# A change to a kernel

A Trainium2 kernel in Tile. Each change is traced through the code before it is run; then its result is given, and at the end why.

## The inputs

From the reference program:

~~~python
D_MODEL = 1024
BATCH = 1
SEQ = 1024
DEPTH = 2
POOL_WINDOWS = (2, 4, 8, 16)
POOL_GROUP = D_MODEL // 8
POOL_WIDTH = POOL_GROUP * len(POOL_WINDOWS)
SSM_D_INNER = D_MODEL
SSM_HEAD_DIM = 64
SSM_HEADS = SSM_D_INNER // SSM_HEAD_DIM
SSM_GROUPS = 2
SSM_STATE = 128
SSM_CONV = 4
SSM_CHUNK = 128
SSM_CONV_DIM = SSM_D_INNER + 2 * SSM_GROUPS * SSM_STATE
EVEN_IN = POOL_WIDTH + SSM_D_INNER + SSM_CONV_DIM + SSM_HEADS
EVEN_MIX = POOL_WIDTH + SSM_D_INNER
FOX_HEADS = 8
FOX_HEAD_DIM = 64
FOX_WIDTH = FOX_HEADS * FOX_HEAD_DIM
MLA_HEADS = 8
MLA_NOPE = 64
MLA_ROPE = 32
MLA_V = 64
MLA_Q_RANK = 512
MLA_KV_RANK = 256
ROPE_THETA = 10000.0
ODD_IN = 3 * FOX_WIDTH + FOX_HEADS + MLA_Q_RANK + MLA_KV_RANK + MLA_ROPE
ODD_MIX = FOX_WIDTH + MLA_HEADS * MLA_V
ATTN_BLOCK = 128
D_FF = -(-8 * D_MODEL // (3 * 256)) * 256
DEEPNORM_ALPHA = (2 * DEPTH) ** 0.25
DEEPNORM_BETA = (8 * DEPTH) ** -0.25
N_EVEN = (DEPTH + 1) // 2
N_ODD = DEPTH // 2
LN_EPS = 1e-5
RMS_EPS = 1e-6
~~~

The reference program's inputs, by name, type and shape:

~~~text
x: float32 [1, 1024, 1024]
even_w_in: float32 [1, 1024, 3088]
pool_w: float32 [1, 4, 128, 128]
pool_scale: float32 [1, 512]
conv_w: float32 [1, 4, 1536]
conv_b: float32 [1, 1536]
dt_bias: float32 [1, 16]
a_log: float32 [1, 16]
d_skip: float32 [1, 16]
ssm_norm_w: float32 [1, 1024]
even_w_out: float32 [1, 1536, 1024]
odd_w_in: float32 [1, 1024, 2344]
fgate_b: float32 [1, 8]
q_norm_w: float32 [1, 512]
w_uq: float32 [1, 512, 768]
kv_norm_w: float32 [1, 256]
w_ukv: float32 [1, 256, 1024]
odd_w_out: float32 [1, 1024, 1024]
ffn_w_gate: float32 [2, 1024, 2816]
ffn_w_up: float32 [2, 1024, 2816]
ffn_w_down: float32 [2, 2816, 1024]
ln_mix_g: float32 [2, 1024]
ln_mix_b: float32 [2, 1024]
ln_ffn_g: float32 [2, 1024]
ln_ffn_b: float32 [2, 1024]
~~~

## The kernel

This version passes the check below. Parts that the changes do not touch are left out, as marked.

~~~python
import math
from contextlib import ExitStack
from itertools import islice
import numpy as np
import concourse.bass as bass
import concourse.tile as tile
from concourse import mybir
from concourse._compat import with_exitstack
F32 = mybir.dt.float32
F32R = mybir.dt.float32r
BF16 = mybir.dt.bfloat16
AF = mybir.ActivationFunctionType
ALU = mybir.AluOpType
AX = mybir.AxisListType
PSUM = bass.MemoryType.PSUM
P = 128
T = 1024
D = 1024
KT = D // P
NT = T // P
D_FF = 2816
NFF = D_FF // P
POOL_WINDOWS = (2, 4, 8, 16)
ALPHA = 4.0 ** 0.25
LN_EPS = 1e-5
RMS_EPS = 1e-6
BIG_NEG = -3.0e38
NCH = T // P
V_CONVW, V_CONVB, V_NORMW, V_DSKIP, V_PSCALE, V_QN, V_KVN, V_DTB, V_FGB, V_ALOG, V_LN, V_N = (
    0, 48, 60, 68, 76, 80, 84, 86, 87, 88, 104, 152)
C_ID, C_TRI, C_TMASK, C_SEL, C_CNT, C_N = 0, 128, 256, 384, 416, 480
def run_all(gen):
    for _ in gen:
        pass
def weave(chain, fill, done):
    live = True
    def pull():
        nonlocal live
        if live:
            try:
                next(fill)
            except StopIteration:
                live = False
    for want in chain:
        if isinstance(want, str):
            while want not in done:
                assert live, want
                pull()
        else:
            for _ in range(want):
                pull()
    while live:
        pull()
class Trunk:
    def __init__(self, ctx, tc, ap):
        self.tc = tc
        self.nc = tc.nc
        self.ap = ap
        self.big = ctx.enter_context(tc.tile_pool(name="big", bufs=47))
        self.cst = ctx.enter_context(tc.tile_pool(name="cst", bufs=1))
        self.sm = ctx.enter_context(tc.tile_pool(name="sm", bufs=4))
        self.pp = ctx.enter_context(tc.tile_pool(name="pp", bufs=1, space=PSUM))
        self.uid = 0
        self.turns = {}
        self.pb_tags = ("p0", "p1")
        self.pf_tags = ("p3",)
        self.odd_tags = ((("p0",), ("p1", "p3")),) * 2 + ((("p0", "p1"), ("p3",)),)
        self.one = True
        self.dt_wait = 4
        self.lead_n = 3
        self.lead_at = (3, 7)
        self.u_at = (0, 2, 4)
        self.f_wait = 3
        self.y_from = 4
        self.dve_even = ("s1", "s3", "r1", "r3")
        self.order = "111222333qqqqkk"
        self.dve = "o"
        self.g0_at = (7, 7, 7, 7)
        self.npool = (False, False)
        self.qlp = True
        self.spread = 2
        self.ahead = 1
        self.xlag = 2
        self.tail = (3, 4)
        self.dma_ahead = 2
        self.w_fox = (0, 1, 2, 3)
        self.lag_fox, self.lag_mla = 1, 1
        self.w_lat = (2, 3, 4, 4)
        self.w_mla = (0, 1, 1, 2)
        self.constants()
    def nm(self, s):
        self.uid += 1
        return f"{s}_{self.uid}"
    def slot(self, shape=(P, 1024), dt=F32, name="b"):
        return self.big.tile(list(shape), dt, tag="big", name=self.nm(name))
    def ps(self, tag, bufs):
        return self.pp.tile([P, 1024 if tag == "pa" else 512], F32, tag=tag, name=self.nm(tag), bufs=bufs)
    def pa(self):
        return self.ps("pa", 2)
    def turn(self, tags):
        self.turns[tags] = n = self.turns.get(tags, -1) + 1
        return self.ps(tags[n % len(tags)], 1)
    def pb(self):
        return self.turn(self.pb_tags)
    def pf(self):
        return self.turn(self.pf_tags)
    def pc(self, w):
        return self.ps(("p2", "p3")[w % 2], 1)
    def small(self, shape, tag, dt=F32, bufs=4):
        return self.sm.tile(list(shape), dt, tag=tag, name=self.nm(tag), bufs=bufs)
    def constants(self):
        nc, c = self.nc, self.cst
        self.con = c.tile([P, C_N], F32, name="con")
        nc.gpsimd.dma_start(out=self.con, in_=self.ap["consts"])
        self.vec = c.tile([P, V_N], F32, name="vec")
        nc.gpsimd.dma_start(out=self.vec, in_=self.ap["vecs"])
        self.ident = self.con[:, C_ID:C_ID + P]
        self.tri = self.con[:, C_TRI:C_TRI + P]
        self.cnt = self.con[:, C_CNT:C_CNT + 64]
        self.idb = c.tile([P, P], BF16, name="idb")
        self.mskb = c.tile([P, P], BF16, name="mskb")
        self.zerob = c.tile([P, P], BF16, name="zerob")
        self.ones = c.tile([P, P], F32, name="ones")
        self.sel = c.tile([P, 24], F32R, name="sel")
    def derive(self):
        nc = self.nc
        nc.vector.tensor_copy(out=self.idb, in_=self.ident)
        nc.vector.tensor_scalar(out=self.mskb, in0=self.con[:, C_TMASK:C_TMASK + P],
                                scalar1=BIG_NEG, scalar2=None, op0=ALU.mult)
        nc.vector.memset(self.zerob, 0.0)
        nc.vector.memset(self.ones, 1.0)
        nc.vector.tensor_copy(out=self.sel, in_=self.con[:, C_SEL:C_SEL + 24])
    def hi(self, out, in_, scale=None):
        if scale is None:
            self.nc.scalar.copy(out=out, in_=in_)
        else:
            self.nc.scalar.activation(out=out, in_=in_, func=AF.Copy if isinstance(scale, float) else AF.Identity,
                                      scale=scale)
    def lo(self, out, in_, hi, scale=None, eng=None):
        eng = eng or self.nc.vector
        if scale is None:
            eng.tensor_tensor(out=out, in0=in_, in1=hi.bitcast(F32), op=ALU.subtract)
        else:
            eng.scalar_tensor_tensor(out=out, in0=in_, scalar=scale, in1=hi.bitcast(F32),
                                     op0=ALU.mult, op1=ALU.subtract)
    def split(self, src, scale=None, eng=None, cols=1024, name="s"):
        h = self.slot((P, cols), F32R, name + "h")
        l = self.slot((P, cols), F32R, name + "l")
        self.hi(h, src, scale)
        self.lo(l, src, h, scale, eng)
        return h, l
    def load_raw(self, src, cols=1024, q=None, name="w"):
        raw = self.slot((P, cols), F32, name + "r")
        (q or self.nc.sync).dma_start(out=raw, in_=src)
        return raw
    def weight(self, src, cols=1024, eng=None, q=None, name="w"):
        raw = self.load_raw(src, cols, q, name)
        return self.split(raw, cols=cols, eng=eng, name=name)
    def mm3_y(self, out, pairs):
        n = len(pairs)
        mm = self.nc.tensor.matmul
        for i, (lh, ll, rh, rl) in enumerate(pairs):
            mm(out=out, lhsT=lh, rhs=rh, start=i == 0, stop=False)
            mm(out=out, lhsT=lh, rhs=rl, start=False, stop=False)
            mm(out=out, lhsT=ll, rhs=rh, start=False, stop=i == n - 1)
            if i % 4 == 3 or i == n - 1:
                yield
    def feat(self, w, xT, half, out):
        run_all(self.feat_y(w, xT, half, out))
    def feat_y(self, w, xT, half, out):
        wh, wl = (a.rearrange("p (k f) -> p k f", f=P) for a in w)
        s = slice(half * 512, half * 512 + 512)
        yield from self.mm3_y(out, [(wh[:, k], wl[:, k], xT[k][0][:, s], xT[k][1][:, s]) for k in range(len(xT))])
    def feat2_y(self, w, xT, ps):
        for h in range(2):
            yield from self.feat_y(w, xT, h, ps[:, h * 512:(h + 1) * 512])
    def tok_mm_y(self, t, lhs, ws, ps):
        ts = slice(t * P, (t + 1) * P)
        for h in range(2):
            s = slice(h * 512, h * 512 + 512)
            yield from self.mm3_y(ps[:, s], [(lhs[k][0][:, ts], lhs[k][1][:, ts], ws[k][0][:, s], ws[k][1][:, s])
                                             for k in range(len(lhs))])
    def tok_mm(self, t, lhs, ws):
        ps = self.pa()
        run_all(self.tok_mm_y(t, lhs, ws, ps))
        return ps
    def tok_halves(self, t, lhs, ws):
        ps = self.pa()
        pieces = self.tok_mm_y(t, lhs, ws, ps)
        n = -(-len(lhs) // 4)
        for h in range(2):
            for _ in range(n):
                next(pieces)
            s = slice(h * 512, h * 512 + 512)
            yield ps[:, s], s
    def rsqrt_small(self, v, n, eps, mul=1.0):
        nc = self.nc
        ve = self.small((P, n), f"ve{n}")
        nc.vector.tensor_scalar(out=ve, in0=v, scalar1=mul, scalar2=eps, op0=ALU.mult, op1=ALU.add)
        r = self.small((P, n), f"rs{n}")
        nc.scalar.activation(out=r, in_=ve, func=AF.Sqrt)
        nc.vector.reciprocal(out=r, in_=r)
        t = self.small((P, n), f"rt{n}")
        nc.vector.tensor_tensor(out=t, in0=r, in1=r, op=ALU.mult)
        nc.vector.tensor_tensor(out=t, in0=t, in1=ve, op=ALU.mult)
        nc.vector.tensor_scalar(out=t, in0=t, scalar1=-0.5, scalar2=1.5, op0=ALU.mult, op1=ALU.add)
        nc.vector.tensor_tensor(out=r, in0=r, in1=t, op=ALU.mult)
        return r
    def ln_vecs(self, g, b):
        out = []
        for v in (g, b):
            s = self.slot(name="lnv")
            self.nc.gpsimd.dma_start(out=s, in_=v.partition_broadcast(P))
            out.append(s)
        return out
    def ln_stats(self, acc, evac):
        nc = self.nc
        st = self.small((P, 2, 6), "bnst")
        for c, s in enumerate(evac):
            nc.vector.bn_stats(out=st[:, c, :], in_=acc[:, s])
        mv = self.small((P, 2), "bnmv")
        nc.vector.bn_aggr(out=mv, in_=st)
        return mv, self.rsqrt_small(mv[:, 1:2], 1, LN_EPS)
    def make_xT(self, accs, half, xT, ln):
        nc = self.nc
        s = slice(half * 512, half * 512 + 512)
        for k in range(KT):
            ps = self.pb() if k % 2 else self.pc(k // 2)
            for j in range(4):
                nc.tensor.transpose(out=ps[:, j * P:(j + 1) * P],
                                    in_=accs[half * 4 + j][:, k * P:(k + 1) * P], identity=self.ident)
            raw = self.slot((P, 512), name="xr")
            c = V_LN + 16 * ln + k
            if k % 2:
                nc.vector.tensor_scalar(out=raw, in0=ps, scalar1=self.vec[:, c:c + 1],
                                        scalar2=self.vec[:, c + 8:c + 9], op0=ALU.mult, op1=ALU.add)
            else:
                nc.scalar.activation(out=raw, in_=ps, func=AF.Identity, scale=self.vec[:, c:c + 1],
                                     bias=self.vec[:, c + 8:c + 9])
            self.hi(xT[k][0][:, s], raw)
            self.lo(xT[k][1][:, s], raw, xT[k][0][:, s], eng=nc.gpsimd if k % 2 else nc.vector)
            yield
    def center(self, acc, mv, r):
        nmr = self.small((P, 1), "nmr")
        self.nc.vector.scalar_tensor_tensor(out=nmr, in0=mv[:, 0:1], scalar=-1.0, in1=r, op0=ALU.mult, op1=ALU.mult)
        self.nc.scalar.activation(out=acc, in_=acc, func=AF.Identity, scale=r, bias=nmr)
    def new_xT(self):
        return [(self.slot(dt=F32R, name="xh"), self.slot(dt=F32R, name="xl")) for _ in range(KT)]
    def finish(self, accs, gb, evac, ln=None, store=None, nxt=None):
        nc = self.nc
        if ln is None:
            gb = self.ln_vecs(*gb)
            for t in range(NT):
                acc = accs[t]
                mv, r = self.ln_stats(acc, evac(t))
                if t < NT - 1:
                    self.center(acc, mv, r)
                    nc.gpsimd.tensor_tensor(out=acc, in0=acc, in1=gb[0], op=ALU.mult)
                    nc.vector.tensor_tensor(out=acc, in0=acc, in1=gb[1], op=ALU.add)
                    nc.sync.dma_start(out=store[t * P:(t + 1) * P, :], in_=acc)
                    continue
                nc.vector.scalar_tensor_tensor(out=acc, in0=acc, scalar=mv[:, 0:1], in1=gb[0],
                                               op0=ALU.subtract, op1=ALU.mult)
                for h in range(2):
                    s = slice(h * 512, h * 512 + 512)
                    nc.vector.scalar_tensor_tensor(out=acc[:, s], in0=acc[:, s], scalar=r, in1=gb[1][:, s],
                                                   op0=ALU.mult, op1=ALU.add)
                    nc.sync.dma_start(out=store[t * P:(t + 1) * P, s], in_=acc[:, s])
            return
        self.xT = xT = self.new_xT()
        for t in range(NT):
            acc = accs[t]
            mv, r = self.ln_stats(acc, evac(t))
            if t in (0, 2):
                next(nxt)
            self.center(acc, mv, r)
            if t == 7:
                next(nxt)
            if t % 4 == 3:
                for k, _ in enumerate(self.make_xT(accs, t // 4, xT, ln)):
                    if t == 7 and k in self.lead_at:
                        next(self.lead, None)
        def late():
            v = self.ln_vecs(*gb)
            for t in range(NT):
                nc.vector.tensor_tensor(out=accs[t], in0=accs[t], in1=v[0], op=ALU.mult)
                nc.vector.tensor_tensor(out=accs[t], in0=accs[t], in1=v[1], op=ALU.add)
                if store is not None:
                    nc.sync.dma_start(out=store[t * P:(t + 1) * P, :], in_=accs[t])
                yield 1
        self.late = late
    def ffn(self, l, accs, ln, store, nxt=None):
        nc, ap = self.nc, self.ap
        raw, wgu = {}, {}
        def load(j):
            if j < NFF:
                raw[j] = [self.load_raw(ap["ffn_w_gate"][l, j]), self.load_raw(ap["ffn_w_up"][l, j]),
                          self.load_raw(ap["ffn_w_down"][l, j * P:(j + 1) * P, :])]
        def split_gu(j):
            if j < NFF:
                wgu[j] = [self.split(raw[j][i], eng=nc.gpsimd, name="wgu") for i in range(2)]
        def gu(j):
            h = self.slot(name="h")
            for half in range(2):
                s = slice(half * 512, half * 512 + 512)
                pg = self.pb()
                yield from self.feat_y(wgu[j][0], xT, half, pg)
                nc.scalar.activation(out=h[:, s], in_=pg, func=AF.Silu)
                pu = self.pc(half)
                yield from self.feat_y(wgu[j][1], xT, half, pu)
                nc.vector.tensor_tensor(out=h[:, s], in0=h[:, s], in1=pu, op=ALU.mult)
                if half == 0 and j == 0:
                    yield
            del wgu[j]
# ... lines 315 to 317 left out
        def down(grp, t):
            ps = self.tok_mm(t, [g[0] for g in grp], [g[1] for g in grp])
            if first[0]:
                nc.vector.scalar_tensor_tensor(out=accs[t], in0=accs[t], scalar=ALPHA, in1=ps,
                                               op0=ALU.mult, op1=ALU.add)
            else:
                nc.vector.tensor_tensor(out=accs[t], in0=accs[t], in1=ps, op=ALU.add)
        def last(t):
            for ps, s in self.tok_halves(t, [g[0] for g in pend], [g[1] for g in pend]):
                nc.vector.tensor_tensor(out=accs[t][:, s], in0=accs[t][:, s], in1=ps, op=ALU.add)
                yield s
# ... lines 329 to 340 left out
        for j in range(NFF):
            load(j + 1)
            run_all(gu(j) if j else g)
            h = hs.pop()
            if j == 0:
                run_all(self.late())
            if pend and j < NFF - self.tail[l] + 1:
                for t in range(NT):
                    down(pend, t)
                first[0] = False
                pend = []
            split_gu(j + 1)
            pend.append((self.split(h, name="h"), self.split(raw.pop(j)[2], eng=nc.gpsimd, name="wd")))
        gb = (ap["ln_ffn_g"][l], ap["ln_ffn_b"][l])
        self.finish(accs, gb, last, ln, store, nxt)
    def log1p_exp(self, x, shape, sign):
        nc = self.nc
# ... lines 358 to 367 left out
        nc.vector.scalar_tensor_tensor(out=ab, in0=ab, scalar=1.0, in1=z, op0=ALU.add, op1=ALU.mult)
        nc.vector.tensor_scalar(out=e, in0=x, scalar1=0.0, scalar2=None, op0=ALU.max if sign > 0 else ALU.min)
        nc.vector.scalar_tensor_tensor(out=ab, in0=ab, scalar=2.0 * sign, in1=e, op0=ALU.mult, op1=ALU.add)
        return ab
    def tok_transpose(self, xb, n):
        nc = self.nc
        ps = self.pb()
        for c in range(NCH):
            nc.tensor.transpose(out=ps[:, c * n:(c + 1) * n], in_=xb[:, c * P:(c + 1) * P],
                                identity=self.ident[0:n, 0:n])
        x = self.small((P, NCH * n), "sp_x", bufs=1)
        nc.vector.tensor_copy(out=x, in_=ps[:, 0:NCH * n])
        return x
    def cum_rows(self, da, n, st=None):
        nc = self.nc
        dup = self.slot((P, NCH * (32 + n)), name="dup").rearrange("p (c h) -> p c h", h=32 + n)
        nc.gpsimd.memset(dup, 0.0)
        nc.vector.tensor_copy(out=dup[:, :, 0:n], in_=da)
        nc.vector.tensor_copy(out=dup[:, :, 32:32 + n], in_=da)
# ... lines 387 to 389 left out
        for q in range(2):
            ps = self.pb()
            for c in range(4):
                nc.tensor.matmul(out=ps[0:32 + n, c * P:(c + 1) * P], lhsT=dup[:, 4 * q + c], rhs=self.tri,
# ... lines 394 to 397 left out
            nc.vector.tensor_tensor(out=st[32:32 + n, s], in0=ps[32:32 + n], in1=tmp[32:32 + n, s].bitcast(F32),
                                    op=ALU.subtract)
        return st
    def preload(self, units, i, ws):
        raw, spl = ws
        while len(raw) < min(i + 1 + self.ahead + self.dma_ahead, len(units)):
            u = units[len(raw)]
            raw.append(self.load_raw(u[1], u[2], q=u[4] if len(u) > 4 else None) if u[1] is not None else None)
        while len(spl) < min(i + 1 + self.ahead, len(units)):
            n = len(spl)
            spl.append(self.split(raw[n], cols=units[n][2], eng=self.nc.vector if units[n][0][0] in self.dve or units[n][0] in self.dve_even else
                                  self.nc.gpsimd, name="w") if raw[n] is not None else None)
            raw[n] = None
    def units_y(self, units, done, ws, first=0):
        for i, unit in enumerate(units):
            if i < first:
                continue
            name, body = unit[0], unit[3]
            self.preload(units, i, ws)
            w, ws[1][i] = ws[1][i], None
            yield from body(w)
            done.add(name)
    def even(self, accs, scratch, nxt):
# ... lines 421 to 423 left out
        R = 80
        st = {}
        c3 = lambda a: a.rearrange("p (c l) -> p c l", l=P)
        def dt_evac(ps):
            xb = self.slot(name="xb")[0:16]
            nc.scalar.activation(out=xb, in_=ps[0:16], func=AF.Identity, bias=vec[0:16, V_DTB:V_DTB + 1])
            st["xb"] = xb
        def dt_chain():
            x = self.tok_transpose(st.pop("xb"), 16)
            v3 = lambda a: a.rearrange("p (c h) -> p c h", h=16)
            dt = self.cst.tile([P, P], F32, name="dt")
            sp = self.log1p_exp(x, (P, P), 1)
            nc.vector.tensor_copy(out=dt, in_=sp)
            ea = self.cst.tile([P, 16], F32, name="ea")
# ... lines 438 to 441 left out
            yield self.dt_wait
            ps = self.pb()
            nc.tensor.matmul(out=ps[:, 0:P], lhsT=self.tri, rhs=da, start=True, stop=True)
            nc.tensor.matmul(out=ps[:, P:2 * P], lhsT=self.ones, rhs=da, start=True, stop=True)
            acs = self.cst.tile([P, P], F32, name="acs")
            cdec = self.cst.tile([P, P], F32, name="cdec")
            dec = self.cst.tile([P, P], F32, name="dec")
            nc.vector.tensor_copy(out=acs, in_=ps[:, 0:P])
            nc.scalar.activation(out=cdec, in_=ps[:, P:2 * P], func=AF.Exp)
            nc.vector.tensor_tensor(out=dec, in0=ps[:, P:2 * P], in1=acs, op=ALU.subtract)
            nc.scalar.activation(out=dec, in_=dec, func=AF.Exp)
            st["dt"], st["acs"], st["cdec"], st["dec"] = (v3(a) for a in (dt, acs, cdec, dec))
            st["acr"] = self.cum_rows(v3(da), 16)
        def u_body(g):
            def body(w):
                ps = self.pa()
                yield from self.feat2_y(w, xT, ps)
                u_rest(g, ps)
            return body
# ... lines 461 to 478 left out
            def body(w):
                ps = self.pa()
                yield from self.feat2_y(w, xT, ps)
                y = self.slot(name="cv")
                cw = vec[:, V_CONVW + 4 * ci:V_CONVW + 4 * ci + 4]
                nc.scalar.activation(out=y, in_=ps, func=AF.Identity, scale=cw[:, 3:4],
                                     bias=vec[:, V_CONVB + ci:V_CONVB + ci + 1])
                for sh in (1, 2, 3):
                    nc.vector.scalar_tensor_tensor(out=y[:, sh:], in0=ps[:, :T - sh], scalar=cw[:, 3 - sh:4 - sh],
                                                   in1=y[:, sh:], op0=ALU.mult, op1=ALU.add)
                nc.scalar.activation(out=y, in_=y, func=AF.Silu)
                dst[key] = y
            return body
        def z_body(t):
            def body(w):
                ps = self.pa()
                yield from self.feat2_y(w, xT, ps)
                zt[t] = self.slot(name="z")
                nc.scalar.activation(out=zt[t], in_=ps, func=AF.Silu)
            return body
# ... lines 499 to 510 left out
        def y_split(t):
            return self.split(ys.pop(t), scale=vec[:, V_NORMW + t:V_NORMW + t + 1], name="y")
        s1 = ([], [])
        yl = []
        def s1_body(i):
            def body(w):
                s1[0].append(y_split(i))
                s1[1].append(w)
                return iter(())
            return body
        def s1_mm(t):
            def body(w):
                if t >= self.y_from and 4 + len(yl) in ys:
                    yl.append(y_split(4 + len(yl)))
                ps = self.pa()
                yield from self.tok_mm_y(t, s1[0], s1[1], ps)
                accs.append(self.slot(name="acc"))
                nc.scalar.copy(out=accs[t], in_=ps)
            return body
# ... lines 530 to 532 left out
        def s2_body(i):
            def body(w):
                s2[1].append(w)
                return iter(())
            return body
        units += [(f"r{i}", wo[(8 + i) * P:(9 + i) * P, :], 1024, s2_body(i)) for i in range(4)]
        def first():
# ... lines 540 to 545 left out
            self.preload(units, 0, wpre)
            pss = [self.pa(), self.pa()]
            mm = nc.tensor.matmul
            for k in range(KT):
# ... lines 550 to 560 left out
        def filler():
            first()
            yield from self.units_y(units, done, wpre)
        def bcast(cols, s, w):
            ps = self.pc(w)
            nc.tensor.matmul(out=ps, lhsT=cols, rhs=st["acr"][0:48, s], start=True, stop=True)
            return ps
        def prep_group(g):
            Bt, cbT = c3(self.slot(name="Bt")), c3(self.slot(name="cbT"))
            for q in range(2):
                ps = self.pb()
                ps2 = self.pc(q)
                for c in range(4):
                    cs = slice((q * 4 + c) * P, (q * 4 + c + 1) * P)
# ... lines 575 to 583 left out
        def chain():
# ... lines 585 to 588 left out
            for g in range(2):
# ... lines 590 to 592 left out
                for t in range(4 * g, 4 * g + 4):
# ... lines 594 to 597 left out
                    def xstep(q):
                        ps = self.pb()
                        c4 = slice(4 * q, 4 * q + 4)
                        for c in range(4):
                            nc.tensor.transpose(out=ps[:, c * P:(c + 1) * P],
                                                in_=xs[t][:, (4 * q + c) * P:(4 * q + c + 1) * P], identity=self.ident)
                        nc.vector.tensor_tensor(out=v4(xdt[:, c4]), in0=v4(c3(ps)),
                                                in1=dtk[:, c4, h0:h0 + 2].unsqueeze(3).to_broadcast([P, 4, 2, 64]),
                                                op=ALU.mult)
                        nc.gpsimd.tensor_tensor(out=v4(xe[:, c4]), in0=v4(xdt[:, c4]),
                                                in1=dec[:, c4, h0:h0 + 2].unsqueeze(3)
                                                .to_broadcast([P, 4, 2, 64]), op=ALU.mult)
                    M = []
                    def lstep(e):
                        h = 2 * t + e
                        L = self.slot(name="L")
                        l3 = c3(L)
                        for q in range(2):
                            ps = bcast(self.sel[0:48, h:h + 1].to_broadcast([48, P]),
                                       slice(q * 512, q * 512 + 512), q)
                            nc.vector.tensor_tensor(out=l3[:, q * 4:q * 4 + 4], in0=c3(ps),
                                                    in1=acs[:, q * 4:q * 4 + 4, h:h + 1]
                                                    .to_broadcast([P, 4, P]), op=ALU.subtract)
                        nc.vector.tensor_scalar(out=L, in0=L, scalar1=0.0, scalar2=None, op0=ALU.min)
                        nc.scalar.activation(out=L, in_=L, func=AF.Exp)
                        nc.gpsimd.tensor_tensor(out=l3, in0=l3, in1=cbT, op=ALU.mult)
                        M.append(l3)
                    def sstep(q):
                        ps = self.pb()
                        for c in range(4 * q, min(4 * q + 4, NCH - 1)):
                            nc.tensor.matmul(out=ps[:, (c % 4) * P:(c % 4 + 1) * P], lhsT=Bt[:, c], rhs=xe[:, c],
# ... lines 629 to 648 left out
                    E = self.slot(name="E")
# ... lines 650 to 657 left out
                    for q in range(2):
                        lo = max(1, 4 * q)
                        ps = self.pb()
                        for c in range(lo, 4 * q + 4):
                            nc.tensor.matmul(out=ps[:, (c % 4) * P:(c % 4 + 1) * P], lhsT=H[:, c],
# ... lines 663 to 667 left out
                    for q in range(2):
                        ps = self.pc(q)
                        for c in range(4 * q, 4 * q + 4):
                            for e in range(2):
# ... lines 672 to 675 left out
                        nc.vector.scalar_tensor_tensor(out=y[:, s], in0=y[:, s],
                                                       scalar=vec[:, V_DSKIP + t:V_DSKIP + t + 1], in1=ps,
                                                       op0=ALU.mult, op1=ALU.add)
                    nc.gpsimd.tensor_tensor(out=y[:, P:], in0=y[:, P:], in1=E[:, P:], op=ALU.add)
                    yield f"z{t}"
                    nc.vector.tensor_tensor(out=y, in0=y, in1=zt.pop(t), op=ALU.mult)
                    sq = self.slot(name="sq")
                    nc.scalar.activation(out=sq, in_=y, func=AF.Square)
                    if t == 0:
                        st["ssum"] = sq
                    else:
                        nc.gpsimd.tensor_tensor(out=st["ssum"], in0=st["ssum"], in1=sq, op=ALU.add)
                    ys[t] = y
        weave(chain(), filler(), done)
# ... lines 690 to 693 left out
        def pool_map(g):
# ... lines 695 to 699 left out
            for q in range(2):
                s = slice(q * 512, q * 512 + 512)
                ps = self.pb()
                nc.tensor.matmul(out=ps, lhsT=pw, rhs=df[:, s], start=True, stop=True)
                sc = vec[:, V_PSCALE + g:V_PSCALE + g + 1]
                self.hi(h[:, s], ps, sc)
                self.lo(l[:, s], ps, h[:, s], sc)
            pool_y.append((h, l))
        ps = self.pc(0)
        for t in range(NT):
            nc.tensor.matmul(out=ps[:, 2 * t:2 * t + 2], lhsT=st["ssum"][:, t * P:(t + 1) * P], rhs=self.ones[:, 0:2],
                             start=True, stop=True)
        r = self.rsqrt_small(ps[:, 0:16], 16, RMS_EPS, 1.0 / D)
        for t in range(NT):
            x = self.slot(name="x")
            nc.sync.dma_start(out=x, in_=ap["x"][t * P:(t + 1) * P, :])
            rt = r[:, 2 * t:2 * t + 1]
            nc.scalar.mul(accs[t], accs[t], rt)
            nc.vector.scalar_tensor_tensor(out=accs[t], in0=x, scalar=ALPHA, in1=accs[t], op0=ALU.mult, op1=ALU.add)
            ps = self.tok_mm(t, yl, ws)
            nc.vector.scalar_tensor_tensor(out=accs[t], in0=ps, scalar=rt, in1=accs[t], op0=ALU.mult, op1=ALU.add)
            if t == 0:
                raw = [self.load_raw(wo[k * P:(k + 1) * P, :]) for k in range(4)]
            if t == 3:
                ws2 = [self.split(x, eng=nc.gpsimd, name="wo") for x in raw]
            if 2 <= t < 6:
                pool_map(t - 2)
        ws = ws2
        gb = (ap["ln_mix_g"][0], ap["ln_mix_b"][0])
        def last(t):
            for ps, s in self.tok_halves(t, pool_y, ws):
                nc.vector.tensor_tensor(out=accs[t][:, s], in0=accs[t][:, s], in1=ps, op=ALU.add)
                yield s
        self.finish(accs, gb, last, 0, None, nxt)
    def odd(self, accs, store, spill, nxt):
        nc, ap = self.nc, self.ap
        vec = self.vec
        SC_F = 0.125
        SC_M = 96.0 ** -0.5
        st = {}
        done = set()
        xT = []
        leading = [True]
        solo = [True]
        c3 = lambda a: a.rearrange("p (c l) -> p c l", l=P)
        def halves(w, src, evac):
            both = self.pa() if solo else None
            for h in range(2):
                ps = both[:, h * 512:(h + 1) * 512] if both is not None else self.pf()
                yield from self.feat_y(w, src, h, ps)
                evac(ps, slice(h * 512, h * 512 + 512))
                if h == 0 and leading:
                    yield
        def misc_body(w):
            kra, krb = self.slot(name="kra"), self.slot(name="krb")
            xb = self.slot(name="xb")[0:8]
            def evac(ps, s):
                nc.scalar.activation(out=xb[:, s], in_=ps[0:8], func=AF.Identity, bias=vec[0:8, V_FGB:V_FGB + 1])
                nc.vector.tensor_tensor(out=kra[64:96, s], in0=ps[64:96], in1=rope[64:96, s], op=ALU.mult)
                nc.vector.tensor_tensor(out=krb[64:96, s], in0=ps[96:128], in1=rope[96:128, s], op=ALU.mult)
            yield from halves(w, xT, evac)
            nc.vector.tensor_tensor(out=kra[64:96], in0=kra[64:96], in1=krb[64:96], op=ALU.add)
            nc.vector.tensor_copy(out=krh, in_=kra[64:96])
            self.lo(krl, kra[64:96], krh)
            st["xb"] = xb
        def f_chain():
            x = self.tok_transpose(st.pop("xb"), 8)
            lf = self.log1p_exp(x, (P, 64), -1)
            yield self.f_wait
            ps = self.pb()
            nc.tensor.matmul(out=ps[:, 0:64], lhsT=self.ones, rhs=lf, start=True, stop=True)
            pre = self.small((1, 64), "pre", bufs=1)
            nc.vector.tensor_copy(out=pre, in_=ps[0:1, 0:64])
            for c in range(1, NCH - 1):
                nc.vector.tensor_tensor(out=pre[:, c * 8:(c + 1) * 8], in0=pre[:, c * 8:(c + 1) * 8],
                                        in1=pre[:, (c - 1) * 8:c * 8], op=ALU.add)
            nc.vector.tensor_tensor(out=lf[0:1, 8:64], in0=lf[0:1, 8:64], in1=pre[:, 0:56], op=ALU.add)
            st["fr"] = self.cum_rows(lf.rearrange("p (c h) -> p c h", h=8), 8, mix)
        def v_tiles(dst, vT, rows, nh, tag):
            w = 64 * nh
            per = 512 // w
            for q in range(NT // per):
                ps = self.pb()
                for c in range(per):
                    b = q * per + c
                    nc.tensor.transpose(out=ps[:, c * w:(c + 1) * w], in_=vT[rows, b * P:(b + 1) * P],
                                        identity=self.ident[rows, rows])
                for e in range(nh):
                    src = ps.rearrange("p (c e n) -> p c e n", e=nh, n=64)[:, :, e]
                    d = c3(dst[e])[:, q * per:(q + 1) * per]
                    self.hi(d[:, :, 0:64], src)
                    self.lo(d[:, :, 64:128], src, d[:, :, 0:64])
        def fox_units(p):
            def q_body(w):
                qs = [self.slot(dt=F32R, name="qs") for _ in range(2)]
                def evac(ps, s):
                    rows = [(e, slice(64 * e, 64 * e + 64), slice(64 - 64 * e, 128 - 64 * e)) for e in range(2)]
                    for e, r, o in rows:
                        self.hi(qs[e][r, s], ps[r], SC_F)
                    for e, r, o in rows:
                        self.lo(qs[e][o, s], ps[r], qs[e][r, s], SC_F)
                yield from halves(w, xT, evac)
                st["q", p] = qs
# ... lines 803 to 805 left out
                def evac(ps, s):
                    rows = [(e, slice(64 * e, 64 * e + 64), slice(64 - 64 * e, 128 - 64 * e)) for e in range(2)]
                    for e, r, o in rows:
                        self.hi(kh[e][r, s], ps[r])
                    for e, r, o in rows:
                        self.lo(kl[r, s], ps[r], kh[e][r, s])
                    for e, r, o in rows:
                        nc.vector.tensor_copy(out=kh[e][o, s], in_=kh[e][r, s])
                yield from halves(w, xT, evac)
                st["k", p] = kh, kl
            def v_body(w):
                vT = self.slot(name="vT")
                yield from halves(w, xT, lambda ps, s: nc.scalar.copy(out=vT[:, s], in_=ps))
                vv = [self.slot(dt=F32R, name="vv") for _ in range(2)]
                v_tiles(vv, vT, slice(0, P), 2, "v")
                st["v", p] = vv
# ... lines 822 to 826 left out
        def spread(gen, every):
            for n, _ in enumerate(gen):
                if defer and n % every == 0 and next(defer[0], True):
                    defer.pop(0)
                yield
        def settle():
            while defer:
                run_all(defer.pop(0))
        def latent_units(base, n, wcol, width, out, name):
            raw = []
            lst = {}
            def mk(i):
                def body(w):
                    r = self.slot(name="craw")
                    sq = self.slot(name="sq")
                    def evac(ps, s):
                        nc.vector.tensor_copy(out=r[:, s], in_=ps)
                        nc.scalar.activation(out=sq[:, s], in_=ps, func=AF.Square)
                    yield from halves(w, xT, evac)
                    raw.append(r)
                    if i == 0:
                        lst["ss"] = sq
                    else:
                        nc.gpsimd.tensor_tensor(out=lst["ss"], in0=lst["ss"], in1=sq, op=ALU.add)
                    if i == n - 1:
                        defer.append(norm())
                return body
            def norm():
                ss = lst["ss"]
                ps = self.pb()
                for t in range(NT):
                    nc.tensor.matmul(out=ps[:, 2 * t:2 * t + 2], lhsT=ss[:, t * P:(t + 1) * P], rhs=self.ones[:, 0:2],
                                     start=True, stop=True)
# ... lines 860 to 862 left out
                for q in range(2):
                    ps = self.pb()
                    for c in range(4):
                        t = 4 * q + c
# ... lines 867 to 877 left out
        def mla_units(h):
            def q_body(w):
                qr = self.slot(name="qr")
                qh, ql = self.slot(dt=F32R, name="qh"), self.slot(dt=F32R, name="ql")
                def evac(ps, s):
                    nc.scalar.mul(qr[0:64, s], ps[0:64], SC_M)
                    nc.vector.scalar_tensor_tensor(out=qr[64:128, s], in0=ps[64:128], scalar=SC_M,
                                                   in1=rope[64:128, s], op0=ALU.mult, op1=ALU.mult)
                yield from halves(w, cq, evac)
                self.hi(qh, qr)
                self.lo(ql, qr, qh, eng=nc.gpsimd if self.qlp else nc.vector)
                st["mq", h] = (qh, ql)
            def kv_body(w):
                if h < 3:
                    kbuf.append((self.slot(dt=F32R, name="kh"), self.slot(dt=F32R, name="kl")))
                    for r in (64, 96):
                        nc.gpsimd.dma_start(out=kbuf[h][0][r:r + 32], in_=krh)
                        nc.gpsimd.dma_start(out=kbuf[h][1][r:r + 32], in_=krl)
                while h > 2 and seen[0] < h + 6:
                    yield
                kh, kl = kbuf[h % 3]
                vT = self.slot(name="vT")
                vv = [self.slot(dt=F32R, name="vv")]
                def evac(ps, s):
                    self.hi(kh[0:64, s], ps[0:64])
                    nc.scalar.copy(out=vT[64:128, s], in_=ps[64:128])
                    self.lo(kl[0:64, s], ps[0:64], kh[0:64, s])
# ... lines 905 to 907 left out
            def body(w):
                if h == 0:
                    settle()
                yield from q_body([a[:, 0:512] for a in w])
                yield from kv_body([a[:, 512:768] for a in w])
# ... lines 913 to 917 left out
            pool[str(p)] = fox_units(p)
        for c in self.order:
            units.append(pool[c].pop(0))
        wo = ap["odd_w_out"]
        g0 = ([], [])
        def g0_body(w):
            g0[len(g0[0]) > len(g0[1])].append(w)
            return iter(())
        def g0_mm(t):
            def body(w):
                a = self.slot(name="acc")
                nc.sync.dma_start(out=a, in_=store[t * P:(t + 1) * P, :])
                ts = slice(t * P, (t + 1) * P)
                for h in range(2):
                    s = slice(h * 512, h * 512 + 512)
                    ps = self.pf()
                    yield from self.mm3_y(ps, [(g0[0][k][0][:, ts], g0[0][k][1][:, ts], g0[1][k][0][:, s],
                                                g0[1][k][1][:, s]) for k in range(4)])
                    nc.vector.scalar_tensor_tensor(out=a[:, s], in0=a[:, s], scalar=ALPHA, in1=ps,
                                                   op0=ALU.mult, op1=ALU.add)
                accs.append(a)
            return body
        for h in range(8):
            units += mla_units(h)
            for i in range(4):
                if self.g0_at[i] == h:
                    units += [(f"o{i}", spill[i * P:(i + 1) * P, :], 1024, g0_body, nc.scalar),
                              (f"w{i}", wo[i * P:(i + 1) * P, :], 1024, g0_body)]
        units += [(f"G{t}", None, 0, g0_mm(t)) for t in range(NT)]
        ws = ([], [])
        for i in range(2):
            ws[0].append(self.load_raw(units[i][1]))
        yield
        for i in range(2):
            ws[1].append(self.split(ws[0][i], eng=nc.gpsimd, name="w"))
        yield
        xT.extend(self.xT)
        lead = [units[i][3](ws[1][i]) for i in range(2)]
        def leads():
            for g in lead:
                for _ in range(3):
                    next(g)
                    yield
            leading.clear()
        self.lead = leads()
        for _ in range(self.lead_n):
            next(self.lead)
        yield
        run_all(self.lead)
        late = self.late
        rope = self.slot(name="rope")
        nc.scalar.dma_start(out=rope[64:128], in_=ap["rope"])
        mix = self.slot(dt=F32R, name="mix")
        krh, krl = mix[64:96], mix[96:128]
        def filler():
            self.preload(units, 1, ws)
            for g, u in zip(lead, units):
                yield from g
                done.add(u[0])
            yield from spread(self.units_y(units, done, ws, 2), self.spread)
        def qk(pairs, u):
            out = []
            for i in (2 * u, 2 * u + 1):
                nk = (i + 1) * P
                if i == 2 * u or nk > 512 or not self.one:
                    ps = self.pa()
                else:
                    ps = ps[:, 512:1024]
                if nk <= 512:
                    off, parts = 0, [(0, nk)]
                else:
                    off, parts = 512 - nk // 2, [(0, nk // 2), (nk // 2, nk)]
                S = ps[:, off:off + nk]
                qs = slice(i * P, (i + 1) * P)
                for a, b in parts:
                    for x, (l, r) in enumerate(pairs):
                        nc.tensor.matmul(out=S[:, a:b], lhsT=l[:, qs], rhs=r[:, a:b], start=x == 0,
                                         stop=x == len(pairs) - 1)
                        if x == 0 and b == nk:
                            nc.tensor.matmul(out=S[:, nk - P:nk], lhsT=self.idb, rhs=self.mskb, start=False,
                                             stop=False)
                out.append(S)
            return out
        def softmax(S, nF):
            prob = []
            n = [x.shape[1] for x in S]
            if sum(n) <= 1024:
                t = self.slot(name="prob")
                prs = [t[:, :n[0]], t[:, n[0]:n[0] + n[1]]]
            else:
                prs = [self.slot(name="prob")[:, :x] for x in n]
            l = self.small((P, 2), "l", bufs=6)
            for i, (s, pr) in enumerate(zip(S, prs)):
                nk = n[i]
                nm = self.small((P, 1), "nm", bufs=8)
                if nF is not None:
                    nc.vector.tensor_tensor_reduce(out=pr, in0=s, in1=nF[:, :nk], scale=-1.0, scalar=-BIG_NEG,
                                                   op0=ALU.add, op1=ALU.min, accum_out=nm)
                    nc.scalar.activation(out=pr, in_=pr, func=AF.Exp, bias=nm, scale=-1.0, accum_out=l[:, i:i + 1])
                else:
                    nc.vector.tensor_reduce(out=nm, in_=s, axis=AX.X, op=ALU.max, negate=True)
                    nc.scalar.activation(out=pr, in_=s, func=AF.Exp, bias=nm, accum_out=l[:, i:i + 1])
            nc.vector.reciprocal(out=l, in_=l)
            eng = nc.gpsimd if self.npool[nF is None] else nc.vector
            for i, pr in enumerate(prs):
                eng.tensor_scalar(out=pr, in0=pr, scalar1=l[:, i:i + 1], scalar2=None, op0=ALU.mult)
            return prs
        def pv(prob, vv, u, ot, e):
            nj = 2 * u + 2
            hl = {}
            def tr(jj):
                ps = self.pb()
                for y in range(2):
                    j = 2 * jj + y
                    for x in range(2):
                        o = ps[:, y * 256 + x * P:y * 256 + (x + 1) * P]
                        if j > 2 * u + x:
                            nc.tensor.matmul(out=o, lhsT=self.idb, rhs=self.zerob, start=True, stop=True)
                        else:
                            nc.tensor.transpose(out=o, in_=prob[x][:, j * P:(j + 1) * P], identity=self.ident)
                t = self.slot(dt=F32R, name="pt")
                self.hi(t[:, 0:512], ps)
                self.lo(t[:, 512:1024], ps, t[:, 0:512])
                hl[jj] = t
            po = self.pc(0)
            tr(0)
            for jj in range(nj // 2):
                if jj + 1 < nj // 2:
                    tr(jj + 1)
                for y in range(2):
                    j = 2 * jj + y
                    for z in range(2):
                        nc.tensor.matmul(out=po[:, 0:256], lhsT=vv[:, j * P:(j + 1) * P],
                                         rhs=hl[jj][:, z * 512 + y * 256:z * 512 + (y + 1) * 256],
                                         start=j == 0 and z == 0, stop=j == nj - 1 and z == 1)
            tmp = self.small((64, 256), "otmp", bufs=2)
            nc.scalar.copy(out=tmp, in_=po[64:128, 0:256])
            nc.vector.tensor_tensor(out=ot[0][64 * e:64 * e + 64, u * 256:(u + 1) * 256], in0=po[0:64, 0:256],
                                    in1=tmp, op=ALU.add)
            if e == 1 and u == NT // 2 - 1:
                nc.scalar.dma_start(out=spill[ot[1] * P:(ot[1] + 1) * P, :], in_=ot[0])
        def bias_row(h):
            nF = self.slot(name="nF")
            for q in range(2):
                s = slice(q * 512, q * 512 + 512)
                ps = self.pb()
                nc.tensor.matmul(out=ps, lhsT=self.sel[0:40, 16 + h:17 + h].to_broadcast([40, P]),
                                 rhs=st["fr"][0:40, s], start=True, stop=True)
                nc.scalar.copy(out=nF[:, s], in_=ps)
            return nF
        def heads():
            nxt = bias_row(0)
            for p in range(4):
# ... lines 1071 to 1074 left out
                for e in range(2):
# ... lines 1076 to 1078 left out
                    yield ([(qs[e], kk[0][e]), (qs[e][r], kk[1][r])], nF, vv[e], ot, e)
                    nxt = bias_row(h + 1) if h < 7 else None
            for h in range(8):
                yield f"mkv{h}"
# ... lines 1083 to 1086 left out
        def chain():
# ... lines 1088 to 1093 left out
            for hd in heads():
                if isinstance(hd, str):
                    yield hd
                    continue
                solo.clear()
                self.pb_tags, self.pf_tags = self.odd_tags[0 if n < 6 else 1 if n < 8 else 2]
                pairs, nF, vv, ot, e = hd
                for u in range(NT // 2):
                    prob = softmax(qk(pairs, u), nF)
                    pend.append((prob, vv, u, ot, e))
                    if len(pend) > (self.lag_fox if n < 8 else self.lag_mla):
                        pv(*pend.pop(0))
                    yield (self.w_fox if n < 6 else self.w_lat if n < 8 else self.w_mla)[u]
                n += 1
                seen[0] = n
            for x in pend:
                pv(*x)
            self.pb_tags, self.pf_tags = ("p0", "p1"), ("p3",)
        weave(chain(), filler(), done)
        raw = []
# ... lines 1114 to 1117 left out
        for o, w in raw:
            os_.append(self.split(o, name="o"))
            ws.append(self.split(w, eng=nc.gpsimd, name="wo"))
        gb = (ap["ln_mix_g"][1], ap["ln_mix_b"][1])
        def last(t):
            for ps, s in self.tok_halves(t, os_, ws):
                nc.vector.tensor_tensor(out=accs[t][:, s], in0=accs[t][:, s], in1=ps, op=ALU.add)
                yield s
        self.finish(accs, gb, last, 2, None, nxt)
@with_exitstack
def tile_trunk(ctx, tc, ap, out):
# ... lines 1129 to 1131 left out
    dram = ctx.enter_context(tc.tile_pool(name="dram", bufs=1, space=bass.MemoryType.DRAM))
    store = dram.tile([T, D], F32, name="store")
    scratch = dram.tile([4 * P, T], F32, name="scratch")
    spill = dram.tile([D, T], F32, name="spill")
    acc = [[], []]
    f1 = k.ffn(1, acc[1], None, out)
    odd = k.odd(acc[1], store, spill, f1)
    f0 = k.ffn(0, acc[0], 1, store, odd)
    k.even(acc[0], scratch, f0)
    run_all(f0)
    run_all(odd)
# ... lines 1143 to 1158 left out
def rope_table():
    f = np.power(np.float32(10000.0), -np.arange(16, dtype=np.float32) / np.float32(16))
    a = (np.arange(T, dtype=np.float32)[None, :] * f[:, None]).astype(np.float64)
    c, s = np.cos(a), np.sin(a)
    return np.concatenate([c, c, -s, s]).astype(np.float32)
# ... lines 1164 to 1212 left out
def kernel(**inputs):
    import concourse.bacc as bacc
    from concourse.bass_utils import run_bass_kernel_spmd
    arrays = {f"in_{n}_dram": a for n, a in prepare(inputs).items()}
    nc = bacc.Bacc("TRN2", target_bir_lowering=False, num_devices=1)
    ap = {n[3:-5]: nc.dram_tensor(n, a.shape, mybir.dt.from_np(a.dtype), kind="ExternalInput").ap()
          for n, a in arrays.items()}
    out = nc.dram_tensor("out_0_dram", (T, D), F32, kind="ExternalOutput").ap()
    with tile.TileContext(nc) as tc:
        tile_trunk(tc, ap, out)
    r = run_bass_kernel_spmd(nc, [arrays], core_ids=[0])
    return r.results[0]["out_0_dram"].reshape(1, T, D)
~~~

## The check

Each version is built for the chip and then run in the instruction-level simulator with its race detector on. The run must end, and the outputs must be finite and agree with the reference within bounds. A version can fail by a data race, a semaphore race, a deadlock, NaN or inf, wrong values, a read of memory that it has not written, or a refusal by the build. The simulator fills memory that was never written with NaN and refuses most reads of bytes that still belong to an earlier tile. Tile gives a tile its slot at its first write; tiles of one tag take their slots in the order in which the code first writes them, while other ready work may be reordered; a deadlock over slots is found when the kernel is built.

## Change 1, to the kernel above

~~~diff
--- before.py
+++ after.py
@@ -68,6 +68,7 @@
         self.one = True
         self.dt_wait = 4
         self.lead_n = 3
+        self.fin = 2
         self.lead_at = (3, 7)
         self.u_at = (0, 2, 4)
         self.f_wait = 3
@@ -225,7 +226,13 @@
         nc = self.nc
         s = slice(half * 512, half * 512 + 512)
         for k in range(KT):
-            ps = self.pb() if k % 2 else self.pc(k // 2)
+            if half == 0:
+                ps = self.pb() if k % 2 else self.pc(k // 2)
+            elif k % 2 == 0:
+                both = self.pa()
+                ps = both[:, 0:512]
+            else:
+                ps = both[:, 512:1024]
             for j in range(4):
                 nc.tensor.transpose(out=ps[:, j * P:(j + 1) * P],
                                     in_=accs[half * 4 + j][:, k * P:(k + 1) * P], identity=self.ident)
@@ -253,14 +260,13 @@
             for t in range(NT):
                 acc = accs[t]
                 mv, r = self.ln_stats(acc, evac(t))
-                if t < NT - 1:
-                    self.center(acc, mv, r)
-                    nc.gpsimd.tensor_tensor(out=acc, in0=acc, in1=gb[0], op=ALU.mult)
-                    nc.vector.tensor_tensor(out=acc, in0=acc, in1=gb[1], op=ALU.add)
+                nc.vector.scalar_tensor_tensor(out=acc, in0=acc, scalar=mv[:, 0:1], in1=gb[0],
+                                               op0=ALU.subtract, op1=ALU.mult)
+                if t < NT - self.fin:
+                    nc.scalar.mul(acc, acc, r)
+                    nc.gpsimd.tensor_tensor(out=acc, in0=acc, in1=gb[1], op=ALU.add)
                     nc.sync.dma_start(out=store[t * P:(t + 1) * P, :], in_=acc)
                     continue
-                nc.vector.scalar_tensor_tensor(out=acc, in0=acc, scalar=mv[:, 0:1], in1=gb[0],
-                                               op0=ALU.subtract, op1=ALU.mult)
                 for h in range(2):
                     s = slice(h * 512, h * 512 + 512)
                     nc.vector.scalar_tensor_tensor(out=acc[:, s], in0=acc[:, s], scalar=r, in1=gb[1][:, s],
~~~

### Trace

1. The hunks in order.
 - Hunk 1 adds `self.fin = 2`, a Python constant.
 - Hunk 2 changes `make_xT`. Half 0 keeps tags p0/p1 (`pb`) and p2/p3 (`pc`). Half 1 takes one [P,1024] tile of tag "pa" for each pair of k: even k uses columns 0:512 and odd k uses 512:1024.
 - Hunk 3 changes the last `finish` (`ln is None`). Every t now does (acc-mean)*g on VectorE. For t < 6 it then does `nc.scalar.mul(acc, acc, r)`, a GpSimd add of gb[1] and a whole-row store. For t = 6 and 7 it takes the two-half path.

2. `self.fin` is set in `__init__` before any method uses it. Its one reader is `if t < NT - self.fin`, so t = 0..5 take the first branch and t = 6, 7 fall through. All 1024 rows are stored once: six whole-row stores, then two rows of tiles in halves.

3. Is hunk 3's arithmetic still the layer norm?
 - The old path was (acc·r - mean·r)·g + b. The new one is ((acc - mean)·g)·r + b, which is equal up to rounding.
 - `mv[:, 0:1]` and `r` are [P,1] scalars written by `ln_stats` before use. `nc.scalar.mul(accs[t], accs[t], rt)` in `even` shows the same form with a [P,1] scale.
 - The GpSimd add has acc and gb[1] in SBUF, so the rule that GpSimd cannot reach PSUM is respected.
 - VectorE, ScalarE, GpSimd and the sync DMA follow each other on the same tile, and each is a tracked dependency. This hunk is sound.

4. PSUM space for hunk 2. "pa" has two buffers of 1024 fp32, that is 4 KiB or two banks each, four banks in all. Tags p0, p1, p2 and p3 take one bank each. The total is eight banks, unchanged by the edit. Columns 0:512 and 512:1024 are separate banks, and each transpose output of 128 columns stays inside one.

5. Python names. `both` is bound at k = 0 when half is 1 and used at k = 1; it is rebound at k = 2, 4 and 6. No odd k precedes its even one. Each half gets four transposes covering all 512 columns, so the evacuation reads only written bytes.

6. Who else holds "pa" while half 1 runs? `make_xT` is called from `finish` at t = 3 (half 0) and t = 7 (half 1). At t = 7, `ln_stats(acc, evac(t))` drains `tok_halves`, whose pa tile is fully consumed by the adds into accs[7]. After `center`, `if t == 7: next(nxt)` runs. There are three such `finish` calls: in `even` with nxt = f0, in `ffn(0)` with nxt = odd, and in `odd` with nxt = f1.

7. The calls with nxt = f0 or f1. The lead pieces are those of `gu(0)`, which takes `pg = self.pb()` and `pu = self.pc(half)`. The printed lines of `gu` hold no pa tile, so half 1 has both pa buffers to itself: k = 0,1 in one, k = 2,3 in the other, then each reused once its two evacuations are done. Part of `ffn` is left out, where the lead is set up. On the printed lines these two calls progress.

8. The call with nxt = odd, at the end of `ffn(0)`. `odd` yields first after the two raw loads (t = 0), then after the splits (t = 2). At t = 7 it resumes at `xT.extend(self.xT)`, builds `lead` from units 0 and 1, and does `next(self.lead)` `lead_n` = 3 times. `leads()` steps each generator three times.
 - Every printed body that reads xT (misc, fox q, k and v, latent) goes through `halves`, although the lines that pick units 0 and 1 are left out.
 - There, `both = self.pa() if solo else None`, and `solo = [True]` is cleared only later in `chain`.
 - For h = 0, `feat_y` over eight k yields after i = 3 and i = 7, then comes evac and the `leading` yield. That makes three steps.
 - So lead 0 has written and evacuated columns 0:512 of its pa tile, call it slot A. Columns 512:1024 of that tile remain to be written by h = 1, which reads `xT[k][0][:, 512:1024]`.

9. Half 1 of `make_xT` by hand.
 - k = 0: `self.pa()` gets slot B. k = 1 fills its second bank. Evacuations by ScalarE and VectorE release B.
 - k = 2: A is still held by lead 0, so B is taken again; k = 3 fills it, and it is released.
 - After k = 3, `if t == 7 and k in self.lead_at` holds, since `lead_at` is (3, 7). `next(self.lead, None)` starts lead 1: its `halves` calls `self.pa()` and its first matmul, over columns 0:512 of xT, takes slot B.
 - k = 4: `both = self.pa()` asks for a third live pa tile. Slot A belongs to lead 0 and slot B to lead 1.

10. Can either slot be freed before k = 4's transposes?
 - Lead 0's tile is released after its h = 1 evac. Those matmuls are issued from `for g, u in zip(lead, units): yield from g` in `filler`, after `run_all(self.lead)`. They read columns 512:1024 of xT[0..7].
 - xT[4] at those columns is written by `self.hi(xT[k][0][:, s], raw)` in `make_xT` at k = 4, with raw evacuated from the very pa tile that is waiting.
 - Lead 1's tile has the same dependency for its own h = 1.
 - So k = 4's tile waits for A or B, and A and B wait for k = 4's xT. The cycle is closed.

11. Could reordering break it? Tiles of one tag get their first writes in code order, so k = 4's tile is fourth in line of those starting at lead 0 (lead 0, k = 0, k = 2, lead 1, then k = 4), and moving lead 1 behind it is not permitted. Independent ready work elsewhere frees neither slot, because the blocking read is a true data dependency. Before the change, half 1 used p0 to p3 and left both pa buffers to the two leads, which matches the two-buffer count exactly.

12. Forecast. Hunk 3 is harmless and the `even` and last-`odd` transitions appear to run. The ffn(0)-to-odd transition needs three pa tiles alive with two buffers, and the third's completion is what the other two need. This happens on every schedule and at slot allocation, so the build is expected to report a deadlock before any value is computed. No fault ranks ahead of it.

Verdict before the run: it deadlocks (chance of passing: 3 in 100).

### Result

The version deadlocked.

~~~text
DeadlockException: Deadlock detected!
Tile pa_1191_8285 (needed by I-8286, InstMatmult from kernel.py::237) is waiting for a slot of tag 'pa' of pool 'pp' (bufs=2); all of that tag's slots are held by pa_1182_8208, pa_1190_8272.
If the tiles on a line above must be live at the same time, raise bufs= for their tag or give some of them another tag.
  line 1227, in kernel: with tile.TileContext(nc) as tc:
~~~

## Trying a fix

Steps 9 and 10 found this fault: pa_1182_8208 is lead 0's tile, pa_1190_8272 is lead 1's, and pa_1191_8285 is the k = 4 tile whose transpose, I-8286, waits for one of the two buffers. From there, half 1 needs other tags at this transition.

~~~diff
--- before.py
+++ after.py
@@ -227,5 +227,5 @@
         s = slice(half * 512, half * 512 + 512)
         for k in range(KT):
-            if half == 0:
+            if half == 0 or (ln == 1 and k > self.lead_at[0]):
                 ps = self.pb() if k % 2 else self.pc(k // 2)
             elif k % 2 == 0:
~~~

Only `ffn(0)` passes ln = 1. There k = 0 to 3 share the buffer that lead 0 leaves, and k = 4 to 7 use p0 to p3, as before the change, so xT completes and both leads can finish. PSUM stays at eight banks, and no pair of k is cut. The risk left is the odd-to-f1 transition, whose lead setup is left out; its printed `gu` takes no pa, so a pass is likely. Chance of passing: 92 in 100.

The patched version passed the check.

The pass confirms that freeing half 1 from "pa" after k = 3 at this transition breaks the cycle; the patched version was not run on a chip. The patch cures the fault for the check, and gives up the change's "pa" tiles for k = 4 to 7 in `ffn(0)`. "half 1 needs other tags" is too strong: by the printed lines, starting lead 1 after k = 7 through `lead_at` would also do; that was not run.

## Why change 1 failed

The rule comes from the message: a tile waits while all slots of its tag are held, and "pa" has `bufs=2`. It becomes a deadlock when each holder can be released only after the waiting tile's own work. The earlier kernel took `self.pb()` and `self.pc(k // 2)` in half 1, so the two leads met two slots and xT could be completed while both stayed open.

On a chip. The build stops while the instructions are being ordered, so no program exists and nothing reaches a chip.

The trace in hindsight. Steps 8 to 10 decided it, and the message confirms two held slots and a waiting matmul.

One step is false. Step 11 calls k = 4's tile "fourth in line", but its own list (lead 0, k = 0, k = 2, lead 1, k = 4) makes it the fifth. The finding does not depend on it.

Steps 7 and 8 leaned on left-out lines, the lead set-up in `ffn` and the choice of units 0 and 1. The message bears out step 8. The patched version alters `make_xT` only for ln = 1, so its pass settles step 7's two other transitions, and it keeps step 3's rewritten `finish`. No second fault was named.

To carry over. When a loop is moved to another tag, count every tile of that tag still open beside it, those of interleaved generators included, against the tag's `bufs`. Where they fill it, ask whether the release of each needs data that the waiting iteration has yet to write.
